# A change to a kernel

A Trainium2 kernel in Tile. Each change is traced through the code before it is run; then its result is given, and at the end why.

## The inputs

From the reference program:

~~~python
D_MODEL = 1024
BATCH = 1
SEQ = 256
DEPTH = 1
HEAD_DIM = 64
ROPE_DIMS = HEAD_DIM // 4
ROPE_THETA = 500000.0
NORM_EPS = 1e-6
NEG_INF = -1e30
NSA_HEADS = 8
NSA_KV_GROUPS = 2
NSA_Q_PER_KV = NSA_HEADS // NSA_KV_GROUPS
CMP_BLOCK = 32
CMP_STRIDE = 16
CMP_HIDDEN = 256
SLC_BLOCK = 64
SLC_TOPN = 16
FORCE_SCORE = 1e3
WIN = 512
NSA_QBLOCK = 64
DIL_PATTERNS = ((128, 1), (512, 4), (2048, 16))
DIL_GROUPS = len(DIL_PATTERNS)
DIL_HEADS_PER_GROUP = 4
DIL_WIDTH = DIL_HEADS_PER_GROUP * HEAD_DIM
DIL_BLOCK = 128
NSA_Q_COLS = NSA_HEADS * HEAD_DIM
NSA_KV_COLS = NSA_KV_GROUPS * HEAD_DIM
NSA_GATE_COLS = 3 * NSA_HEADS
DIL_COLS = DIL_GROUPS * 3 * DIL_WIDTH
MERGE_COLS = 2 * D_MODEL
IN_COLS = NSA_Q_COLS + 6 * NSA_KV_COLS + NSA_GATE_COLS + DIL_COLS + MERGE_COLS
PEER_HEADS = 8
PEER_NKEYS = 128
PEER_TOPK = 16
PEER_QDIM = 128
PEER_N_EXPERTS = PEER_NKEYS ** 2
PEER_CHUNK = 128
kernel_name = "hybrid_nsa_dilated_peer_block"
_drawn_inputs = setup_inputs
def setup_inputs(seed: int = 0) -> dict:
    key = jax.random.key(seed)
    ks = jax.random.split(key, 24)
    f32 = jnp.float32
    def nrm(k, shape, scale):
        return jax.random.normal(k, shape, f32) * scale
    def gain(k, shape):
        return 1.0 + 0.02 * jax.random.normal(k, shape, f32)
    flat = CMP_BLOCK * HEAD_DIM
    nsa_w = NSA_HEADS * HEAD_DIM
    return {
        "x": nrm(ks[0], (BATCH, SEQ, D_MODEL), 1.0),
        "norm1_g": gain(ks[1], (D_MODEL,)),
        "w_in": nrm(ks[2], (D_MODEL, IN_COLS), D_MODEL ** -0.5),
        "nsa_q_norm": gain(ks[3], (HEAD_DIM,)),
        "nsa_k_norm": gain(ks[4], (3, HEAD_DIM)),
        "cmp_pe_k": nrm(ks[5], (CMP_BLOCK, HEAD_DIM), 0.1),
        "cmp_w1_k": nrm(ks[6], (flat, CMP_HIDDEN), flat ** -0.5),
        "cmp_w2_k": nrm(ks[7], (CMP_HIDDEN, HEAD_DIM), CMP_HIDDEN ** -0.5),
        "cmp_pe_v": nrm(ks[8], (CMP_BLOCK, HEAD_DIM), 0.1),
        "cmp_w1_v": nrm(ks[9], (flat, CMP_HIDDEN), flat ** -0.5),
        "cmp_w2_v": nrm(ks[10], (CMP_HIDDEN, HEAD_DIM), CMP_HIDDEN ** -0.5),
        "dil_q_norm": gain(ks[11], (DIL_GROUPS, HEAD_DIM)),
        "dil_k_norm": gain(ks[12], (DIL_GROUPS, HEAD_DIM)),
        "w_up_nsa": nrm(ks[13], (nsa_w, D_MODEL), nsa_w ** -0.5),
        "w_up_dil": nrm(ks[14], (DIL_WIDTH, D_MODEL), DIL_WIDTH ** -0.5),
        "w_o": nrm(ks[15], (D_MODEL, D_MODEL), D_MODEL ** -0.5),
        "norm2_g": gain(ks[16], (D_MODEL,)),
        "peer_wq": nrm(ks[17], (D_MODEL, PEER_HEADS * PEER_QDIM), D_MODEL ** -0.5),
        "peer_subkeys": nrm(ks[18], (2, PEER_NKEYS, PEER_QDIM // 2), (PEER_QDIM // 2) ** -0.5),
        "peer_u": nrm(ks[19], (PEER_N_EXPERTS, D_MODEL), D_MODEL ** -0.5),
        "peer_v": nrm(ks[20], (PEER_N_EXPERTS, D_MODEL), PEER_HEADS ** -0.5),
    }
def setup_inputs(seed=0):
    import zlib
    import numpy as np
    out = dict(_drawn_inputs(seed))
    spreads = {}
    factors = {'norm1_g': 3.621,
     'nsa_q_norm': 6.065,
     'nsa_k_norm': 7.173,
     'cmp_pe_k': 4.306,
     'dil_q_norm': 6.74,
     'dil_k_norm': 7.067,
     'cmp_pe_v': 6.56,
     'norm2_g': 6.858}
    for name, (base, spread) in spreads.items():
        noise = np.random.default_rng([zlib.crc32(name.encode()), seed]).standard_normal(out[name].shape)
        drawn = base * np.exp(spread * noise) if base else spread * noise
        out[name] = __import__('jax').numpy.asarray(drawn.astype(out[name].dtype))
    for name, factor in factors.items():
        out[name] = (out[name] * factor).astype(out[name].dtype)
    return out
~~~

## The kernel

This version passes the check below. Parts that the changes do not touch are left out, as marked.

~~~python
import numpy as np
from contextlib import ExitStack
import concourse.bass as bass
import concourse.tile as tile
from concourse import mybir
from concourse.masks import make_identity
from concourse._compat import with_exitstack
F32 = mybir.dt.float32
F32R = mybir.dt.float32r
BF16 = mybir.dt.bfloat16
F16 = mybir.dt.float16
I32 = mybir.dt.int32
U32 = mybir.dt.uint32
AF = mybir.ActivationFunctionType
OP = mybir.AluOpType
AX = mybir.AxisListType
PSUM = bass.MemoryType.PSUM
S, D, HD = 256, 1024, 64
KT = D // 128
NT = S // 128
NCMP = (S - 32) // 16 + 1
# ... lines 22 to 24 left out
NH, NK, TOPK = 8, 128, 16
LIMS = (4, 8, 12, 16)
def _runs(lim):
    out = []
    for a in range(lim):
        n = lim // (a + 1)
        if out and out[-1][2] == n:
            out[-1][1] += 1
        else:
            out.append([a, 1, n])
    return out
RUNS = {lim: _runs(lim) for lim in LIMS}
NPAIR = {lim: sum(r * n for _, r, n in RUNS[lim]) for lim in LIMS}
# ... lines 38 to 43 stand in the diff
        self.chains = []
        self.n = 0
    def add(self, gen, prio=0, delay=0.0):
        self.n += 1
        self.chains.append([self.now + delay, prio, self.n, gen])
    def _step(self, c):
        try:
            pe, wait = next(c[3])
        except StopIteration:
            self.chains.remove(c)
            return
        self.now += pe
        c[0] = self.now + wait
    def poll(self):
        while True:
# ... lines 59 to 61 left out
            self._step(min(r, key=lambda c: (c[1], c[2])))
# ... lines 63 to 66 left out
    def drain(self):
        while self.chains:
            self.now = max(self.now, min(c[0] for c in self.chains))
            self.poll()
@with_exitstack
def tile_hybrid_nsa_dilated_peer(ctx, tc, x, win, wgate, consts, gains, gcols, n1g, n2g, pe, w1, w2, wun, wud, wo, wq, subk,
                                 cpos, pu, pv, out):
    nc = tc.nc
    ctx.enter_context(tc.manual_schedule())
    const = ctx.enter_context(tc.tile_pool(name="const", bufs=1))
    keep = ctx.enter_context(tc.tile_pool(name="keep", bufs=1))
    ring = ctx.enter_context(tc.tile_pool(name="ring", bufs=3))
    RAW, GT = 4, 4
    od = Order()
    items = [win[i] for i in range(12)]
    for i in range(8):
# ... lines 83 to 89 stand in the diff
        while st["load"] < min(n, len(items)):
            i = st["load"]
            t = ring.tile([128, 1024], F32, name="raw", bufs=RAW)
            nc.sync.dma_start(t, items[i])
            raws[i] = t
            st["load"] += 1
    def hi_to(n):
        while st["hi"] < min(n, len(items)):
            i = st["hi"]
            load_to(i + 1)
            his[i] = ring.tile([128, 1024], F32R, name="hi", bufs=4)
            nc.scalar.activation(his[i], raws[i], AF.Copy)
            st["hi"] += 1
    def lo_to(n):
        while st["lo"] < min(n, len(items)):
            i = st["lo"]
            hi_to(i + 1)
            lo = ring.tile([128, 1024], F32R, name="lo")
            nc.vector.tensor_tensor(lo, raws.pop(i), his[i], op=OP.subtract)
            parts[i] = (his.pop(i), lo)
            st["lo"] += 1
            load_to(i + 1 + RAW)
    def flush():
        fs, after[:] = list(after), []
        for f in fs:
            f()
    def take(ahead=3):
        i = st["use"]
        st["use"] += 1
        flush()
        hi_to(i + ahead + 1)
        lo_to(i + ahead)
        return parts.pop(i)
    def mm3(ps, s_, m_, first, last):
        nc.tensor.matmul(ps, s_[0], m_[0], start=first, stop=False, skip_group_check=True)
        nc.tensor.matmul(ps, s_[0], m_[1], start=False, stop=False, skip_group_check=True)
        nc.tensor.matmul(ps, s_[1], m_[0], start=False, stop=last, skip_group_check=True)
    def sl(part, a, n):
        return part[0][:, a:a + n], part[1][:, a:a + n]
    psTr = ctx.enter_context(tc.tile_pool(name="psTr", bufs=2, space=PSUM))
    psP = ctx.enter_context(tc.tile_pool(name="psP", bufs=2, space=PSUM))
    qctx = ExitStack()
    psQ = qctx.enter_context(tc.tile_pool(name="psQ", bufs=2, space=PSUM))
    xctx = ExitStack()
    xpool = xctx.enter_context(tc.tile_pool(name="xp", bufs=1))
    x1 = xpool.tile([128, NT, D], F32, name="x1")
    nc.sync.dma_start(x1[:, 0, :], x[0])
    nc.sync.dma_start(x1[:, 1, :], x[1])
    g1 = const.tile([128, KT], F32, name="g1")
    nc.scalar.dma_start(g1, n1g)
    load_to(RAW)
    mctx = ExitStack()
    mconst = mctx.enter_context(tc.tile_pool(name="mconst", bufs=1))
# ... lines 143 to 146 left out
    nc.sync.dma_start(gn, bass.AP(tensor=gains.tensor, offset=gains.offset, ap=[[0, 128], [HD, 10], [1, 16]]))
    gcol = mconst.tile([128, 10], F32, name="gcol")
    nc.sync.dma_start(gcol, gcols)
    wg = mconst.tile([128, KT, 24], F32, name="wg")
# ... lines 151 to 155 left out
    mhalf = const.tile([128, 1], F32, name="mhalf")
    nc.vector.memset(mhalf, -0.5)
    ident = const.tile([128, 128], F32, name="ident")
    make_identity(nc, ident)
# ... lines 160 to 166 left out
    def rms_rstd(pool, ss, n, width, tag):
        p = ss.shape[0]
        m = pool.tile([128, n], F32, name=tag + "m")
        nc.vector.tensor_scalar(m[:p], ss, 1.0 / width, EPS, op0=OP.mult, op1=OP.add)
        r = pool.tile([128, n], F32, name=tag + "r")
        nc.gpsimd.tensor_tensor(r[:p], m[:p], mhalf[:p, 0:1].to_broadcast([p, n]), op=OP.pow)
        return r[:p]
    def norm_T(pool, src, gain, banks_, fill, first, tag):
        dst_h = keep.tile([128, KT, S], F32R, name="T_h")
        dst_l = keep.tile([128, KT, S], F32R, name="T_l")
        dg = pool.tile([128, NT, 128], F32, name="diag", bufs=1)
        ss = pool.tile([128, NT, 2], F32, name="nss")
        m = pool.tile([128, NT, 2], F32, name="nm")
        h = [slice(0, 512), slice(512, 1024)]
        xg = src if banks_ is None else pool.tile([128, NT, D], F32, name="xg", bufs=1)
        for t in range(NT):
            junk = pool.tile([128, D], BF16, name="njunk", bufs=1)
            mt = m[:, t, 0:1]
            if banks_ is None:
                nc.scalar.activation(junk, src[:, t], AF.Square, accum_out=ss[:, t, 0:1])
                nc.vector.tensor_scalar(mt, ss[:, t, 0:1], EPS * D, None, op0=OP.add)
            else:
                for d in range(2):
                    nc.vector.tensor_tensor(src[:, t, h[d]], src[:, t, h[d]], banks_[t][d], op=OP.add)
                    nc.scalar.activation(junk[:, h[d]], src[:, t, h[d]], AF.Square, accum_out=ss[:, t, d:d + 1])
                nc.vector.tensor_tensor(xg[:, t, h[0]], src[:, t, h[0]], gain[:, h[0]], op=OP.mult)
                nc.vector.scalar_tensor_tensor(mt, ss[:, t, 0:1], EPS * D, ss[:, t, 1:2], op0=OP.add, op1=OP.add)
# ... lines 194 to 197 left out
        ps = [pl.tile([128, 2, S], F32, name=nm) for nm, pl in ((tag, first), (tag, first), ("tr", psTr), ("tr", psTr))]
# ... lines 199 to 218 left out
    mix = cx.enter_context(tc.tile_pool(name="mix", bufs=1))
    work = cx.enter_context(tc.tile_pool(name="work", bufs=2))
    warm = psTr.tile([128, 128], F32, name="tr")
    for _ in range(24):
# ... lines 223 to 228 left out
    tok = lambda T, k, t: (T[0][:, k, t * 128:(t + 1) * 128], T[1][:, k, t * 128:(t + 1) * 128])
# ... lines 230 to 287 left out
    def blocks(p):
        for kv in range(2):
            xp = work.tile([128, 16, 2, NCMP], F32, name="xp", bufs=1)
            for g in range(2):
                for l2 in range(2):
                    rows = slice(g * 64, g * 64 + 64)
                    v = p[rows, kv, l2:l2 + 1]
                    src = bass.AP(tensor=v.tensor, offset=v.offset, ap=[list(v.ap[0]), [2, 16], [16, NCMP]])
                    nc.vector.tensor_tensor(xp[l2 * 64:l2 * 64 + 64, :, g, :], src,
                                            pes[rows, kv, l2::2].unsqueeze(2).to_broadcast([64, 16, NCMP]), op=OP.add)
            xs = mix.tile([128, 16, 32 + NG], F32R, name="xs%d" % kv)
# ... lines 299 to 304 left out
    XP = []
    NG, BLK = 2 * NCMP, 4000
    sel = mconst.tile([32 + NG, NG], F32, name="sel")
    nc.gpsimd.tensor_tensor(sel, ident[0:32 + NG, 0:NG], ident[0:32 + NG, 32:32 + NG], op=OP.add)
    def rope(q4, at, bt, nh, np_):
        T = q4.shape[1]
        a = work.tile([128, T, nh, 16], F32, name="ra")
# ... lines 312 to 328 left out
        nc.vector.tensor_tensor(q, s8, r.unsqueeze(2).to_broadcast([128, 8, HD]), op=OP.mult)
# ... lines 330 to 334 left out
        tp = psTr.tile([128, 2, S], F32, name="tr")
# ... lines 336 to 345 left out
    def f_gate():
        p = psP.tile([128, NT, 2, 24], F32, name="pj")
        for t in range(NT):
            for k in range(KT):
# ... lines 350 to 352 left out
                nc.tensor.matmul(p[:, t, 0, :], l, wgs[:, k, 0, :], start=False, stop=(k == KT - 1),
                                 skip_group_check=True)
# ... lines 355 to 363 left out
    def f_cmp():
        p = psQ.tile([32 + NG, 2, 256], F32, name="pv")
        for kv in range(2):
            for q in range(4):
                w = take()
                for l in range(4):
                    lp = q * 4 + l
                    xs = XP[kv][:, lp, :]
# ... lines 372 to 380 left out
        p = psTr.tile([128, 2, 2, NG], F32, name="tr")
# ... lines 382 to 387 left out
        p = psQ.tile([NCMP, 2, 2, HD], F32, name="pv")
# ... lines 389 to 404 left out
        tp = psTr.tile([128, NCMP], F32, name="tr")
# ... lines 406 to 414 left out
    def stats(key, nh):
        if key not in stat:
            stat[key] = tuple(mix.tile([128, nh], F32, name="%s_%s_%d" % ((n,) + key)) for n in ("mx", "nm", "den"))
# ... lines 418 to 421 left out
    class Unit:
        def __init__(u, key, t, heads, nh, need, qf, kf, vf, masks, fin, cmp_=False):
            u.key, u.t, u.heads, u.nh, u.need = key, t, heads, nh, need
            u.qf, u.kf, u.vf, u.masks, u.fin, u.cmp = qf, kf, vf, masks, fin, cmp_
# ... lines 426 to 430 left out
                sp = psQ.tile([128, n, NCMP], F32, name="S")
# ... lines 432 to 442 left out
            sp = psQ.tile([128, n, nk * 128], F32, name="S")
# ... lines 444 to 462 left out
                tp = psTr.tile([NCMP, n, 128], F32, name="tr")
# ... lines 464 to 469 left out
            tp = psTr.tile([128, n, nk, 128], F32, name="tr")
# ... lines 471 to 479 left out
        def pv(u):
            if u.key not in banks:
                banks[u.key] = psQ.tile([128, u.nh, HD], F32, name="pv")
# ... lines 483 to 522 left out
    for t in range(NT):
        for br in (1, 2):
            per = 4 // (t + 1)
            for a in range(0, 8, 2 * per):
                for par in range(2):
                    last = a + 2 * per == 8 and par == 1
# ... lines 529 to 542 left out
    def dil_out(t, g, po):
# ... lines 544 to 560 left out
        nc.vector.tensor_reduce(zs, zz.rearrange("p g h -> p h g"), op=OP.add, axis=AX.X)
        nc.vector.reciprocal(zs, zs)
        nc.vector.tensor_tensor(w, w, zs.unsqueeze(1).to_broadcast([128, 3, 4]), op=OP.mult)
        for i in range(3):
            cb = w[:, i, :].unsqueeze(2).to_broadcast([128, 4, HD])
            dst = yD[:, t] if i == 0 else work.tile([128, 4, HD], F32, name="dtmp")
            nc.vector.tensor_tensor(dst, dpo[t, i], cb, op=OP.mult)
            if i:
                nc.vector.tensor_tensor(yD[:, t], yD[:, t], dst, op=OP.add)
    dil_units = []
    for t in range(NT):
        for g in range(3):
            for par in range(2):
                dil_units.append(Unit(
# ... lines 575 to 579 left out
    def q_sink(i):
        def f(tp):
            nc.scalar.activation(qT[:, 2 * i:2 * i + 2, :], tp, AF.Copy, scale=gcol[:, 0:1])
            have.add("qT%d" % i)
        return f
    def k_sink(tp):
        for kind in range(2):
            rows = slice(kind * 64, kind * 64 + 64)
            gc = gcol[rows, 2 + kind:3 + kind]
            nc.scalar.activation(kT[0:64, kind], tp[rows], AF.Copy, scale=gc)
            nc.vector.tensor_scalar(kT[64:128, kind], tp[rows], gc, None, op0=OP.mult)
        have.add("kT")
    def d_sink(dst, g, nm, gid):
        def f(tp):
            nc.scalar.activation(dst[:, g], tp, AF.Copy, scale=gcol[:, gid:gid + 1])
            have.add("%s%d" % (nm, g))
        return f
    def copy_to(dst, nm):
        def f(p):
            nc.scalar.activation(dst, p, AF.Copy)
            have.add(nm)
        return f
    heads = lambda gains_, sink: (lambda p: od.add(c_heads(p, gains_, sink), -1))
    od.fill(f_proj(heads([0], q_sink(0))))
    od.fill(f_proj(heads([0], q_sink(1))))
    after.append(gate_weights)
# ... lines 606 to 609 left out
    od.add(lane(nsa_units + dil_units), 0)
    cmp_ = f_cmp()
    def dil_pieces():
        for g in range(3):
            yield from f_proj(heads([4 + g], d_sink(dqT, g, "dq", 4 + g)))
            yield from f_proj(heads([7 + g], d_sink(dkT, g, "dk", 7 + g)))
            yield from f_proj(copy_to(vD[:, :, g, :], "dv%d" % g))
    def with_cmp_first():
        d = dil_pieces()
        yield next(d)
        yield next(d)
        for i in range(8):
            yield next(cmp_)
            if i == 7:
                next(cmp_, None)
            yield next(d)
        yield from d
# ... lines 627 to 631 left out
    def t_split(srcs, dst, k0, scale=1.0):
        p = psTr.tile([128, 2, S], F32, name="tr")
        for j in range(2):
            for t in range(NT):
                nc.tensor.transpose(p[:, j, t * 128:(t + 1) * 128], srcs(t, j), ident)
        nc.scalar.activation(dst[0][:, k0:k0 + 2, :], p, AF.Copy, scale=scale)
        nc.vector.scalar_tensor_tensor(dst[1][:, k0:k0 + 2, :], p, scale, dst[0][:, k0:k0 + 2, :],
                                       op0=OP.mult, op1=OP.subtract)
    def ysrc(k0):
        def f(t, j):
            k = k0 + j
            v = yN[:, t, 2 * k:2 * k + 2, :] if k < 4 else yD[:, t, 2 * (k - 4):2 * (k - 4) + 2, :]
            return v.rearrange("p h d -> p (h d)")
# ... lines 645 to 648 left out
    def f_up_nsa():
        for c in range(4):
            if c == 3:
                od.drain()
                t_split(ysrc(4), yT, 4)
            w = take()
            p = psP.tile([128, NT, 256], F32, name="pj")
            for t in range(NT):
                for k in range(4):
                    mm3(p[:, t, :], tok(yT, k, t), sl(w, k * 256, 256), k == 0 and t == 0, k == 3)
            v = sig[:, :, 0, c * 256:(c + 1) * 256]
            after.append(lambda p=p, v=v: nc.vector.scalar_tensor_tensor(v, v, 1.0, p, op0=OP.add, op1=OP.mult))
            yield 2616
    od.fill(f_up_nsa())
    flush()
# ... lines 664 to 671 stand in the diff
        for k in range(2):
            mm3(p, tok(yT, 4 + k, t), sl(w, k * 512, 512), k == 0, k == 1)
        cs = slice(d * 512, (d + 1) * 512)
        v = sig[:, t, 1, cs]
        nc.vector.scalar_tensor_tensor(v, v, 1.0, p, op0=OP.add, op1=OP.mult)
# ... lines 677 to 683 stand in the diff
    for t in range(NT):
        up_dil(0, w, t)
    w = take()
    up_dil(1, w, 0)
    m_split(0)
    up_dil(1, w, 1)
    for k in range(2, KT, 2):
        m_split(k)
        for j in ((0, 1), (2, 3), (4,))[k // 2 - 1]:
            w = take()
            for t in range(NT):
                w_o(j, w, t)
    wl = [take(3 - i) for i in range(3)]
    for t in range(NT):
        for j in range(3):
            w_o(KT - 3 + j, wl[j], t)
    def next_split(t):
# ... lines 701 to 707 stand in the diff
    A1 = big.tile([128, 96, S], F32, name="A1")
    tp_ = ctx.enter_context(tc.tile_pool(name="tp", bufs=2))
    iotah = tp_.tile([128, NK], F16, name="iotah", bufs=1)
    eT = tp_.tile([128, S, 2, 2], F16, name="eT", bufs=1)
    gT = tp_.tile([128, S, 2, 2], F16, name="gT", bufs=1)
    tctx = ExitStack()
    tk = tctx.enter_context(tc.tile_pool(name="tk", bufs=1))
    sub = tk.tile([128, NK], F32, name="sub")
    nc.scalar.dma_start(sub, subk)
    iota = tk.tile([128, 4, NK], F32, name="s", bufs=2)[:, 0, :]
    nc.gpsimd.iota(iota, pattern=[[1, NK]], base=0, channel_multiplier=0, allow_small_or_imprecise_dtypes=True)
    nc.vector.tensor_copy(iotah, iota)
    qs = tk.tile([128, NH, S], F32, name="qs")
    cps = tk.tile([128, cpos.shape[1]], F32, name="cps")
    nc.scalar.dma_start(cps, bass.AP(tensor=cpos.tensor, offset=cpos.offset, ap=[[0, 128], [1, cpos.shape[1]]]))
    A2 = []
    def Ae(e, n, t0=0, t1=S):
        return A1[:, e:e + n, t0:t1] if e < 96 else A2[0][:, e - 96:e - 96 + n, t0:t1]
    def cols_mm(p):
        w = take()
        for k in range(KT):
            mm3(p, sl(w, k * 128, 128), (hn[0][:, k, :], hn[1][:, k, :]), k == 0, k == KT - 1)
    for h in range(0, NH, 2):
        p = psP.tile([128, 2, S], F32, name="pj")
        for j in range(2):
            cols_mm(p[:, j, :])
        nc.scalar.activation(qs[:, h:h + 2, :], p, AF.Copy)
    FMIN = -3.0e38
    def select(t):
        ts_ = slice(t * 128, (t + 1) * 128)
        vals = tk.tile([128, NH, 2, 16], F32, name="vals")
        idx = tk.tile([128, NH, 2, 16], U32, name="idx")
        for h in range(0, NH, 4):
            for c in range(2):
                p = psTr.tile([128, 4, NK], F32, name="tr")
                for j in range(4):
                    nc.tensor.matmul(p[:, j, :], qs[c * 64:c * 64 + 64, h + j, ts_], sub[c * 64:c * 64 + 64, :],
                                     start=True, stop=True)
                s = tk.tile([128, 4, NK], F32, name="s", bufs=2)
                nc.scalar.activation(s, p, AF.Copy)
                yield 0
                g = [(vals[:, h + j, c, :], idx[:, h + j, c, :], s[:, j, :]) for j in range(4)]
                for half in range(2):
# ... lines 751 to 753 left out
                    yield 800
                    for v, i, sv in g:
                        nc.vector.max_index(i[:, a], v[:, a], sv)
                    yield 800
                    if half == 0:
                        for v, i, sv in g:
                            nc.vector.match_replace(out=sv, in_to_replace=v[:, a], in_values=sv, imm_value=FMIN)
                        yield 800
        idf = tk.tile([128, NH, 2, 16], F32, name="idf")
        nc.vector.tensor_copy(idf, idx)
        nc.vector.tensor_scalar(idf[:, :, 0, :], idf[:, :, 0, :], float(NK), None, op0=OP.mult)
        cand = tk.tile([128, NH, NCAND], F32, name="cand")
        codes = []
        def pairs(dst, src, eng, runs):
            o = 0
            for a, na, n in runs:
                eng.tensor_tensor(dst[:, :, o:o + na * n].rearrange("p h (a b) -> p h a b", b=n),
                                  src[:, :, 0, a:a + na].unsqueeze(3).to_broadcast([128, NH, na, n]),
                                  src[:, :, 1, 0:n].unsqueeze(2).to_broadcast([128, NH, na, n]), op=OP.add)
                o += na * n
        pairs(cand, vals, nc.vector, RUNS[16])
        for lim in LIMS:
            code = tk.tile([128, NH, NPAIR[lim]], F32, name="code%d" % lim)
            pairs(code, idf, nc.gpsimd, RUNS[lim])
            codes.append(code)
        yield 1500
        sc = tk.tile([128, NH, 16], F32, name="sc%d" % t)
        ci = tk.tile([128, NH, 16], U32, name="ci")
        for h0 in range(0, NH, 4):
            for half in range(2):
# ... lines 784 to 788 left out
                yield 1000
                if half == 0:
                    for h in range(h0, h0 + 4):
                        nc.vector.match_replace(out=cand[:, h, :], in_to_replace=sc[:, h, a], in_values=cand[:, h, :],
                                                imm_value=FMIN)
                    yield 500
# ... lines 795 to 798 left out
        for i, lim in enumerate(LIMS):
# ... lines 800 to 802 left out
        for job in jobs + [None]:
            if job:
# ... lines 805 to 807 left out
                oh = tk.tile([128, 800], F32, name="oh", bufs=2)[:, :hn_ * 4 * n].rearrange(
                    "p (h k c) -> p h k c", h=hn_, k=4)
                hs = slice(h0, h0 + hn_)
                nc.vector.tensor_tensor(oh, cps[:, o:o + n].unsqueeze(1).unsqueeze(1).to_broadcast(sh),
                                        cf[:, hs, lim - 4:lim].unsqueeze(3).to_broadcast(sh), op=OP.is_equal)
                nc.gpsimd.tensor_tensor(oh, oh, codes[i][:, hs, :].unsqueeze(2).to_broadcast(sh), op=OP.mult)
                yield 60 + hn_ * 4 * n * 1.05
            if prev:
                i, lim, h0, hn_, o_ = prev
                nc.vector.tensor_reduce(ef[:, h0:h0 + hn_, lim - 4:lim], o_, op=OP.add, axis=AX.X)
                yield 60 + hn_ * 4 * NPAIR[lim] * 1.05
            prev = job + (oh,) if job else None
        flat = lambda z: z.rearrange("p h k -> p (h k)")
        ei = tk.tile([128, NH * 16], I32, name="ei")
# ... lines 822 to 828 stand in the diff
        cm = tk.tile([128, NH], F32, name="cm")
        nc.vector.tensor_copy(cm, sc[:, :, 0])
        nc.vector.tensor_tensor(sc, sc, cm.unsqueeze(2).to_broadcast([128, NH, 16]), op=OP.subtract)
        nc.scalar.activation(sc, sc, AF.Exp)
        yield 1500
        den = tk.tile([128, NH], F32, name="den")
        nc.vector.tensor_reduce(den, sc, op=OP.add, axis=AX.X)
        nc.vector.reciprocal(den, den)
        nc.vector.tensor_scalar(den, den, GSCALE, None, op0=OP.mult)
        nc.vector.tensor_tensor(sc, sc, den.unsqueeze(2).to_broadcast([128, NH, 16]), op=OP.mult)
        yield 1200
        g = sc.rearrange("p h k -> p (h k)")
        p = psTr.tile([128, 4, 128], F32, name="tr")
        for j, z in enumerate((e1, e2, g)):
            nc.tensor.transpose(p[:, j, :], z, ident)
        twice = lambda z: z.unsqueeze(2).to_broadcast([128, 128, 2])
        for i in range(2):
            nc.scalar.activation(eT[:, ts_, i, :], twice(p[:, i, :]), AF.Copy)
        nc.scalar.activation(gT[:, ts_, 0, :], twice(p[:, 2, :]), AF.Copy)
        nc.vector.tensor_tensor(gT[:, ts_, 1, :], twice(p[:, 2, :]), gT[:, ts_, 0, :], op=OP.subtract)
        yield 300
    prog = {"T": 0, "C": 0}
    def one_hots(t0):
        o1 = tp_.tile([128, GT, NK], F16, name="oh1", bufs=3)
        eq = tp_.tile([128, GT, NK], F16, name="eq", bufs=1)
        o2 = tp_.tile([128, GT, 2, NK], F16, name="oh2", bufs=3)
        pairs_ = lambda z: z.rearrange("p t (e two) -> p t e two", two=2)
        sh = [128, GT, NK // 2, 2]
        io = iotah.rearrange("p (e two) -> p e two", two=2).unsqueeze(1).to_broadcast(sh)
        for i, o in enumerate((o1, eq)):
            nc.vector.tensor_tensor(pairs_(o), io, eT[:, t0:t0 + GT, i, :].unsqueeze(2).to_broadcast(sh), op=OP.is_equal)
        sh = [128, GT, 2, NK // 2, 2]
# ... lines 861 to 872 stand in the diff
        for lo_, hi_ in ((0, 96), (96, 128)):
            m = min(max(C, lo_), hi_)
            if m > lo_:
                av = Ae(lo_, m - lo_, t0, t0 + GT)
# ... lines 877 to 883 stand in the diff
            nc.scalar.activation(Ae(e, 2, T, S), p[:, :, T:], AF.Gelu_apprx_tanh)
        if T:
            tmp = tp_.tile([128, 2, S], F32, name="w0")
            nc.scalar.activation(tmp[:, :, :T], p[:, :, :T], AF.Gelu_apprx_tanh)
# ... lines 888 to 908 stand in the diff
                gate_evac(t0, p)
            q_ps[:] = ps
            t0 = next(groups, None)
            if t0 is None:
# ... lines 913 to 919 stand in the diff
                try:
                    state["budget"] -= next(sel)
                except StopIteration:
                    state["sel"] = True
                    open_a2()
                    break
        else:
# ... lines 927 to 932 stand in the diff
    for e in range(NK):
        if e % 2 == 0:
            p = psP.tile([128, 2, S], F32, name="pj")
        if e == 96:
            for _ in sel:
                pass
            state["sel"] = True
            open_a2()
        cols_mm(p[:, e % 2, :])
        if e % 2 == 0 and pend is not None:
            u_evac(*pend)
        vector_work()
        if e % 2:
# ... lines 946 to 982 stand in the diff
def _consts():
    p = np.arange(128)[:, None]
    k = np.arange(128)[None, :]
    z = lambda ok: np.where(ok, 0.0, NEG)
    m = [z(k <= p), z(k >= p)]
    for dil in (4, 16):
        m += [z((k <= p) & ((p - k) % dil == 0)), z((p - k) % dil == 0)]
    half = 8
    inv = (np.float32(ROPE_THETA) ** (-(np.arange(half, dtype=np.float32) * np.float32(2.0) / np.float32(16)))).astype(np.float32)
    def tab(pos):
        ang = (pos.astype(np.float32)[:, None] * inv[None, :]).astype(np.float32)
        c, s = np.cos(ang), np.sin(ang)
        return np.concatenate([c, c], 1), np.concatenate([-s, s], 1)
    t0, t1 = tab(np.arange(128)), tab(np.arange(128, 256))
    ce = np.arange(128) * 16 + 31
    tc_ = tab(ce)
    cend = ce[:NCMP]
    tt = np.arange(128)[:, None]
    cm = [z(cend[None, :] <= tt + 128 * t) for t in range(2)]
    cv = [(tt + 128 * t >= 31).astype(np.float32) for t in range(2)]
    return np.ascontiguousarray(np.concatenate(m + [t0[0], t1[0], t0[1], t1[1], tc_[0], tc_[1]] + cm + cv, 1), dtype=np.float32)
def _positions():
    flat = {}
    for a, rows, n in RUNS[16]:
        for r in range(rows):
            for b in range(n):
                flat[a + r, b] = len(flat)
    return np.array([[flat[a + r, b] for lim in LIMS for a, rows, n in RUNS[lim] for r in range(rows)
                      for b in range(n)]], np.float32)
def _prepare(i):
    c = np.ascontiguousarray
# ... lines 1014 to 1016 left out
    for n, k in (("q", 512), ("kc", 128), ("vc", 128), ("ks", 128), ("vs", 128), ("kw", 128), ("vw", 128),
                 ("gate", 24), ("dil", 2304), ("mg", 2048)):
        col[n] = np.arange(o, o + k)
        o += k
    order = np.concatenate([col["q"], col["ks"][:64], col["kw"][:64], col["ks"][64:], col["kw"][64:],
                            col["vs"], col["vw"], col["kc"], col["vc"],
                            col["dil"], col["mg"]])
    def chunks(m, n):
        r = m.shape[0] // 128
        return c(m.reshape(r, 128, n, m.shape[1] // n).transpose(2, 1, 0, 3)).reshape(n, 128, -1)
    def halves(m):
        n = m.shape[0]
        return c(m.reshape(n, 128, 2, 1024).transpose(0, 2, 1, 3)).reshape(2 * n, 128, 1024)
    pe = np.stack([np.concatenate([z.T, z.T], 0) for z in (i["cmp_pe_k"], i["cmp_pe_v"])], 1)
# ... lines 1031 to 1036 stand in the diff
        "win": halves(chunks(w[:, order], 22)),
        "wgate": c(w[:, col["gate"]].reshape(KT, 128, 24).transpose(1, 0, 2)),
        "consts": _consts(),
        "gains": c(gains),
        "gcols": c(np.concatenate([gains.T, gains.T], 0)),
        "n1g": c(i["norm1_g"].reshape(KT, 128).T),
        "n2g": c(i["norm2_g"]),
        "pe": c(pe),
        "w1": c(w1),
        "w2": c(w2),
        "wun": chunks(i["w_up_nsa"], 4),
        "wud": chunks(i["w_up_dil"], 2),
        "wo": i["w_o"].reshape(KT, 128, D),
# ... lines 1050 to 1057 stand in the diff
    import concourse.bacc as _bacc
    from concourse.bass_utils import run_bass_kernel_spmd as _run
    nc = _bacc.Bacc("TRN2", target_bir_lowering=False, num_devices=1)
    data = _prepare({k: np.asarray(v) for k, v in inputs.items()})
    arrays, args = {}, []
    for name in _INS:
        a = np.ascontiguousarray(data[name])
        arrays[f"in_{name}_dram"] = a
        args.append(nc.dram_tensor(f"in_{name}_dram", a.shape, mybir.dt.from_np(a.dtype), kind="ExternalInput").ap())
    args.append(nc.dram_tensor("out_0_dram", (NT, 128, D), F32, kind="ExternalOutput").ap())
    with tile.TileContext(nc) as tc:
        tile_hybrid_nsa_dilated_peer(tc, *args)
    r = _run(nc, [arrays], core_ids=[0])
    return np.asarray(r.results[0]["out_0_dram"]).reshape(1, S, D)
~~~

## The check

Each version is built for the chip and then run in the instruction-level simulator with its race detector on. The run must end, and the outputs must be finite and agree with the reference within bounds. A version can fail by a data race, a semaphore race, a deadlock, NaN or inf, wrong values, a read of memory that it has not written, or a refusal by the build. The simulator fills memory that was never written with NaN and refuses most reads of bytes that still belong to an earlier tile. Tile gives a tile its slot at its first write; tiles of one tag take their slots in the order in which the code first writes them, while other ready work may be reordered; a deadlock over slots is found when the kernel is built. The race detector takes semaphore waits and drains, with what follows from them, as order. Queue order serves between TensorE's matmuls and transposes, except in the row-tile case below; on another engine it does not order a compute instruction's write after an earlier compute instruction's read, whatever the distance. It also counts as data races, when nothing orders them, two engines on one PSUM bank and 32-partition quadrant, reads included; two matmuls from different row tiles of one tiling mode into one bank and quadrant; and two Pool instructions in which different Q7 cores both read or both write the same 16 partitions, the cores being counted from each operand's start partition. A wait on an engine's compute instruction covers its earlier compute instructions. Most reads of SBUF or PSUM bytes last written under another tensor's name are refused, padding included.

## Change 1, to the kernel above

~~~diff
--- before.py
+++ after.py
@@ -38,6 +38,11 @@
 OPAIR = {lim: sum(NPAIR[x] for x in LIMS if x < lim) for lim in LIMS}
 NCAND = NPAIR[16]
 GSCALE = 2.0 ** 14
+PRE, POST = 14, 2
+ND = PRE + POST
+NW = NK - ND
+S1, CAP0, CAPC = 17, 70, 93
+KEY, PAD = 32768.0, NW * 128.0
 class Order:
     def __init__(self):
         self.now = 0.0
@@ -83,7 +88,11 @@
         items += [w1[i], win[12 + i]]
     items += [win[i] for i in range(20, 44)] + [wun[i] for i in range(4)] + [wud[i] for i in range(2)]
     items += [wo[i] for i in range(KT)] + [wq[i] for i in range(NH)]
-    items += [pu[i] for i in range(NK)] + [pv[i] for i in range(NK)]
+    v_col = lambda i: pv[i * 128:(i + 1) * 128]
+    items += [pu[i] for i in range(NK)] + [v_col(i) for i in range(PRE)]
+    dram = ctx.enter_context(tc.tile_pool(name="dram", bufs=1, space=bass.MemoryType.DRAM))
+    x1d = dram.tile([NT, 128, D], F32, name="x1d")
+    ad = dram.tile([NW * 128 + 1, S], F32, name="ad")
     st = {"load": 0, "hi": 0, "lo": 0, "use": 0}
     raws, his, parts, after = {}, {}, {}, []
     def load_to(n):
@@ -664,8 +673,9 @@
     qctx.close()
     g2 = work.tile([128, D], F32, name="g2", bufs=1)
     nc.scalar.dma_start(g2, bass.AP(tensor=n2g.tensor, offset=n2g.offset, ap=[[0, 128], [1, D]]))
-    psV = ctx.enter_context(tc.tile_pool(name="psV", bufs=1, space=PSUM))
-    acc = [[psV.tile([128, 512], F32, name="acc%d%d" % (t, d)) for d in range(2)] for t in range(NT)]
+    octx = ExitStack()
+    psO = octx.enter_context(tc.tile_pool(name="psO", bufs=1, space=PSUM))
+    acc = [[psO.tile([128, 512], F32, name="acc%d%d" % (t, d)) for d in range(2)] for t in range(NT)]
     mT = (keep.tile([128, KT, S], F32R, name="T_h"), keep.tile([128, KT, S], F32R, name="T_l"))
     def up_dil(d, w, t):
         p = psP.tile([128, 512], F32, name="pj")
@@ -677,7 +687,7 @@
         nc.vector.tensor_tensor(sig[:, t, 0, cs], sig[:, t, 0, cs], v, op=OP.add)
     def w_o(k, w, t):
         for d in range(2):
-            mm3(acc[t][d], tok(mT, k, t), sl(w, d * 512, 512), k == 0, False)
+            mm3(acc[t][d], tok(mT, k, t), sl(w, d * 512, 512), k == 0, k == KT - 1)
     def m_split(k):
         t_split(lambda t, j: sig[:, t, 0, (k + j) * 128:(k + j + 1) * 128], mT, k, 0.5)
     w = take()
@@ -701,7 +711,13 @@
         lo_to(st["use"] + min(t, 1) + 1)
         hi_to(st["use"] + 2)
     hn = norm_T(work, x1, g2, acc, next_split, psP, "pj")
+    for t in range(NT):
+        nc.sync.dma_start(x1d[t], x1[:, t, :])
     cx.close()
+    octx.close()
+    gctx = ExitStack()
+    psG = gctx.enter_context(tc.tile_pool(name="psG", bufs=1, space=PSUM))
+    used = psG.tile([128, NT, NK], F32, name="used")
     mctx.close()
     xctx.close()
     big = ctx.enter_context(tc.tile_pool(name="big", bufs=1))
@@ -822,7 +838,9 @@
         nc.vector.tensor_copy(ei, flat(ef))
         ej, e1, e2 = flat(ci).bitcast(I32), flat(cf), flat(ef)
         nc.vector.tensor_scalar(ej, ei, 7, None, op0=OP.logical_shift_right)
+        nc.vector.tensor_tensor(ej, ej, ei, op=OP.add)
         nc.vector.tensor_scalar(ei, ei, NK - 1, None, op0=OP.bitwise_and)
+        nc.vector.tensor_scalar(ej, ej, NK - 1, None, op0=OP.bitwise_and)
         nc.vector.tensor_copy(e1, ej)
         nc.vector.tensor_copy(e2, ei)
         yield 600
@@ -861,12 +879,23 @@
         nc.vector.tensor_tensor(o2.rearrange("p t i (e two) -> p t i e two", two=2), pairs_(eq).unsqueeze(2).to_broadcast(sh),
                                 gT[:, t0:t0 + GT].unsqueeze(3).to_broadcast(sh), op=OP.mult)
         return o1, o2
-    def gate_mm(oh):
-        p = psTr.tile([128, GT, NK], F32, name="tr")
+    def gate_mm(t0, oh):
+        p = psG.tile([128, GT, NK], F32, name="gp", bufs=3)
         for j in range(GT):
             for i in range(2):
                 nc.tensor.matmul(p[:, j, :], oh[0][:, j, :], oh[1][:, j, i, :], start=(i == 0), stop=(i == 1))
+            nc.tensor.matmul(used[:, t0 // 128, :], oh[0][:, j, :], oh[1][:, j, 0, :], start=(t0 == 0 and j == 0),
+                             stop=(t0 == S - GT and j == GT - 1), skip_group_check=True)
         return p
+    writes = []
+    def a_write(e, n, t0, t1):
+        def f():
+            nc.sync.dma_start(ad[(e - ND) * 128:(e - ND + n) * 128, t0:t1].rearrange("(e p) t -> p e t", p=128), Ae(e, n, t0, t1))
+        writes.append(f)
+    def some_writes(n):
+        fs, writes[:] = writes[:n], writes[n:]
+        for f in fs:
+            f()
     def gate_evac(t0, p):
         pt = p.rearrange("p t e -> p e t")
         C = prog["C"]
@@ -877,7 +906,11 @@
                 nc.vector.scalar_tensor_tensor(av, pt[:, lo_:m, :], 1.0 / GSCALE, av, op0=OP.mult, op1=OP.mult)
             if hi_ > m:
                 nc.scalar.activation(Ae(m, hi_ - m, t0, t0 + GT), pt[:, m:hi_, :], AF.Copy, scale=1.0 / GSCALE)
-        prog["T"] = t0 + GT
+        T = prog["T"] = t0 + GT
+        if T % 128 == 0:
+            n = 4 if T < S else 8
+            for e in range(ND, C, n):
+                a_write(e, min(n, C - e), T - 128, T)
     def u_evac(e, p):
         T = prog["T"]
         if T < S:
@@ -888,21 +921,24 @@
             av = Ae(e, 2, 0, T)
             nc.vector.tensor_tensor(av, av, tmp[:, :, :T], op=OP.mult)
         prog["C"] = e + 2
+        if e >= ND and T >= 128:
+            a_write(e, 2, 0, T - T % 128)
     def picks():
         for t in range(NT):
             yield from select(t)
     def open_a2():
         if not A2:
             tctx.close()
-            big2 = ctx.enter_context(tc.tile_pool(name="big2", bufs=1))
+            big2 = bctx.enter_context(tc.tile_pool(name="big2", bufs=1))
             A2.append(big2.tile([128, 32, S], F32, name="A2"))
+    bctx = ExitStack()
     sel = picks()
     state = {"sel": False, "budget": 0.0, "owed": 0.0}
     groups = iter(range(0, S, GT))
     q_oh, q_ps = [], []
     def groups_step(n):
         for _ in range(n):
-            ps = [(t0, gate_mm(oh)) for t0, oh in q_oh[:1]] if len(q_oh) == 2 or state.get("end") else []
+            ps = [(t0, gate_mm(t0, oh)) for t0, oh in q_oh[:1]] if len(q_oh) == 2 or state.get("end") else []
             if ps:
                 q_oh.pop(0)
             for t0, p in q_ps:
@@ -913,7 +949,68 @@
                 state["end"] = True
             else:
                 q_oh.append((t0, one_hots(t0)))
+    idx = {}
+    def lists():
+        fl = tp_.tile([128, NT, NK], F32, name="oh1", bufs=3)
+        nc.vector.tensor_scalar(fl, used, 0.0, None, op0=OP.is_gt)
+        yield 300
+        kk = tp_.tile([128, 2, NK], F32, name="oh1", bufs=3)
+        di = tp_.tile([128, 2, 128], F32, name="oh1", bufs=3)
+        idm = tp_.tile([128, 2, 128], F32, name="eq", bufs=1)
+        nc.gpsimd.iota(idm[:, 0, :], pattern=[[128, 128]], base=-int(PAD) - ND * 128, channel_multiplier=1,
+                       allow_small_or_imprecise_dtypes=True)
+        nc.gpsimd.tensor_copy(di, ident.unsqueeze(1).to_broadcast([128, 2, 128]))
+        cols = lambda z: z[:, ND:NK]
+        u0, u1, ids = cols(fl[:, 0, :]), cols(fl[:, 1, :]), cols(idm[:, 0, :])
+        k, s_ = kk[:, 0, :NW], kk[:, 1, :NW]
+        nc.vector.tensor_scalar(k, u0, -2.0, 1.0, op0=OP.mult, op1=OP.add)
+        nc.vector.tensor_tensor(k, k, u1, op=OP.mult)
+        nc.vector.scalar_tensor_tensor(k, u0, 3.0, k, op0=OP.mult, op1=OP.add)
+        yield 550
+        nc.vector.scalar_tensor_tensor(s_, k, 0.5, ids, op0=OP.is_gt, op1=OP.mult)
+        nc.vector.tensor_scalar(k, k, PAD / KEY, KEY, op0=OP.add, op1=OP.mult)
+        nc.vector.tensor_tensor(k, k, s_, op=OP.add)
+        yield 550
+        for level in range(2):
+            for r in range(0, NW, 8):
+                nc.vector.max(s_[:, r:r + 8], k)
+                if r + 8 < NW:
+                    nc.vector.match_replace(out=k, in_to_replace=s_[:, r:r + 8], in_values=k, imm_value=PAD)
+                yield 380
+            if level == 0:
+                p = psTr.tile([128, NW], F32, name="tr")
+                d2 = di.rearrange("p a b -> p (a b)")
+                for j in range(16):
+                    o = (128 - 5 * j) % 128
+                    nc.tensor.matmul(p[:, j:NW:16], d2[:, o:o + 128], s_[:, j:NW:16], start=True, stop=True)
+                nc.scalar.activation(k, p, AF.Copy)
+                yield 1500
+        ei = tp_.tile([128, 4, 128], I32, name="eT", bufs=1)
+        idx["a"], idx["v"] = ei[:, 0, :], ei[:, 1, :]
+        nc.vector.tensor_copy(ei[:, 2, :NW], s_)
+        nc.vector.tensor_scalar(ei[:, 0, :NW], ei[:, 2, :NW], int(KEY) - 1, None, op0=OP.bitwise_and)
+        nc.vector.tensor_scalar(ei[:, 1, :NW], ei[:, 0, :NW], ND * 128, NK * 128 - 1, op0=OP.add, op1=OP.min)
+        yield 550
+        c = fl[:, 0, 0:1]
+        nc.vector.tensor_scalar(c, s_[:, CAPC:CAPC + 1], PAD + 0.5, None, op0=OP.is_gt)
+        nc.vector.scalar_tensor_tensor(c, s_[:, CAP0:CAP0 + 1], 2.0 * KEY, c, op0=OP.is_ge, op1=OP.add)
+        nc.vector.scalar_tensor_tensor(c, s_[:, S1 - 1:S1], 3.0 * KEY, c, op0=OP.is_lt, op1=OP.add)
+        p = psTr.tile([1, 1], F32, name="tr")
+        nc.tensor.matmul(p, c, mhalf, start=True, stop=True)
+        nc.vector.tensor_scalar(ei[0:1, 3, 0:1], p, -0.25, None, op0=OP.is_lt)
+        idx["more"] = ei[0:1, 3, 0:1]
+        yield 300
+    mk = lists()
+    def list_work(ns):
+        state["lists"] = state.get("lists", 0.0) + ns
+        while mk_on and state["lists"] > 0:
+            try:
+                state["lists"] -= next(mk)
+            except StopIteration:
+                mk_on.clear()
+    mk_on = [True]
     def vector_work():
+        some_writes(1)
         if not state["sel"]:
             state["budget"] += SEL_NS
             while state["budget"] > 0:
@@ -927,6 +1024,8 @@
             state["owed"] += RATE
             n = int(state["owed"])
             state["owed"] -= n
+            if state.get("end") and not q_oh and not q_ps:
+                list_work(1200)
             groups_step(n)
     SEL_NS, RATE = 1450, 0.87
     pend = None
@@ -946,37 +1045,135 @@
             pend = (e - 1, p)
     while not (state.get("end") and not q_oh and not q_ps):
         groups_step(1)
+        some_writes(1)
     ws = {}
-    def w_split(c):
+    def w_split(a, key):
         wh = tp_.tile([128, 2, S], F32R, name="w0")
         wl = tp_.tile([128, 2, S], F32R, name="oh2", bufs=3)
-        a = Ae(2 * c, 2)
         nc.scalar.activation(wh, a, AF.Copy)
         nc.vector.tensor_tensor(wl, a, wh, op=OP.subtract)
-        ws[c] = (wh, wl)
-    w_split(0)
+        ws[key] = (wh, wl)
+    w_split(Ae(0, 2), 0)
     u_evac(*pend)
-    def v_mm(e, t, v, d, last):
+    if not idx and state.get("lists") is None:
+        list_work(1)
+    gctx.close()
+    psV = ctx.enter_context(tc.tile_pool(name="psV", bufs=1, space=PSUM))
+    acc = [[psV.tile([128, 512], F32, name="acc%d%d" % (t, d)) for d in range(2)] for t in range(NT)]
+    begun = set()
+    def v_mm(w, j, t, v, d, last=False):
         ts_ = slice(t * 128, (t + 1) * 128)
         for n, (w_, v_) in enumerate(((0, 0), (0, 1), (1, 0))):
-            nc.tensor.matmul(acc[t][d], ws[e // 2][w_][:, e % 2, ts_], v[v_][:, d * 512:(d + 1) * 512],
-                             start=False, stop=last and n == 2, skip_group_check=True)
-    for e in range(0, NK - 2):
-        if e % 2 == 0:
-            w_split(e // 2 + 1)
+            nc.tensor.matmul(acc[t][d], w[w_][:, j, ts_], v[v_][:, d * 512:(d + 1) * 512],
+                             start=(t, d) not in begun, stop=last and n == 2, skip_group_check=True)
+            begun.add((t, d))
+    def fetch(s_, v, a):
+        for o, src, z in ((v, pv, idx["v"]), (a, ad, idx["a"])):
+            nc.gpsimd.indirect_dma_start(out=o, out_offset=None, in_=src,
+                                         in_offset=bass.IndirectOffsetOnAxis(ap=z[:, s_:s_ + 1], axis=0))
+    class Slots:
+        NV = 5
+        def __init__(u, seq, pool):
+            u.seq, u.pool = seq, pool
+            u.n = {"v": 0, "hi": 0, "lo": 0, "w": 0}
+            u.raw, u.a, u.hi, u.part, u.w = {}, {}, {}, {}, {}
+        def gather(u, n):
+            while u.n["v"] < min(n, len(u.seq)):
+                i = u.n["v"]
+                s_ = u.seq[i][0]
+                if i % 2 == 0:
+                    u.a[i // 2] = u.pool.tile([128, 2, S], F32, name="ag", bufs=3)
+                    if i + 1 == len(u.seq):
+                        nc.vector.memset(u.a[i // 2][:, 1, :], 0.0)
+                u.raw[i] = u.pool.tile([128, 1024], F32, name="vg", bufs=u.NV)
+                fetch(s_, u.raw[i], u.a[i // 2][:, i % 2, :])
+                u.n["v"] += 1
+        def split(u, hi, lo, w):
+            while u.n["w"] < min(w, (len(u.seq) + 1) // 2):
+                c = u.n["w"]
+                w_split(u.a.pop(c), "s")
+                u.w[c] = ws.pop("s")
+                u.n["w"] += 1
+            while u.n["hi"] < min(hi, len(u.seq)):
+                i = u.n["hi"]
+                u.hi[i] = ring.tile([128, 1024], F32R, name="hi", bufs=4)
+                nc.scalar.activation(u.hi[i], u.raw[i], AF.Copy)
+                u.n["hi"] += 1
+            while u.n["lo"] < min(lo, len(u.seq)):
+                i = u.n["lo"]
+                t = ring.tile([128, 1024], F32R, name="lo")
+                nc.vector.tensor_tensor(t, u.raw.pop(i), u.hi[i], op=OP.subtract)
+                u.part[i] = (u.hi.pop(i), t)
+                u.n["lo"] += 1
+                u.gather(min(i + 1 + u.NV, 2 * u.n["w"] + 6))
+        def step(u, i):
+            u.gather(min(i + u.NV, 2 * u.n["w"] + 6))
+            u.split(i + 4, i + 3, i // 2 + 2)
+            v = u.part.pop(i)
+            for t in u.seq[i][1]:
+                for d in range(2):
+                    v_mm(u.w[i // 2], i % 2, t, v, d)
+        def run(u):
+            for i in range(len(u.seq)):
+                yield u.step(i)
+    one = [(s_, (0,)) for s_ in range(S1)] + [(s_, (1,)) for s_ in range(CAP0, CAPC)]
+    two = [(s_, (0, 1)) for s_ in range(S1, CAP0)]
+    seq = sorted([((i + 0.5) / len(z), z[i]) for z in (one, two) for i in range(len(z))])
+    main = None
+    def open_slots():
+        bctx.close()
+        gat = ctx.enter_context(tc.tile_pool(name="gat", bufs=1))
+        m = Slots([z for _, z in seq], gat)
+        m.gather(5)
+        return m, gat
+    zero = tp_.tile([128, 2, S], F32, name="w0")
+    nc.gpsimd.memset(zero[0:1], 0.0)
+    nc.sync.dma_start(ad[NW * 128:NW * 128 + 1, :], zero[0:1, 0, :])
+    for e in range(PRE):
+        if e % 2 == 0 and e + 2 < PRE:
+            w_split(Ae(e + 2, 2), e // 2 + 1)
+        some_writes(1)
+        list_work(1000)
+        if main is None and not writes and not mk_on:
+            main, gat = open_slots()
         v = take()
         for t in range(NT):
             for d in range(2):
-                v_mm(e, t, v, d, False)
-    v = [take(), take()]
+                v_mm(ws[e // 2], e % 2, t, v, d)
+    if main is None:
+        some_writes(len(writes))
+        list_work(1e9)
+        main, gat = open_slots()
+    for i, _ in enumerate(main.run()):
+        if i == 20:
+            more = nc.values_load(idx["more"], min_val=0, max_val=1,
+                                  skip_runtime_bounds_check_because="a comparison gives 0 or 1")
+    items += [v_col(PRE + i) for i in range(POST)]
+    v = [take(1), take(1)]
     xs = []
     for t in range(NT):
         xs.append(ring.tile([128, 1024], F32, name="raw", bufs=RAW))
-        nc.sync.dma_start(xs[t], x[t])
+        nc.sync.dma_start(xs[t], x1d[t])
+    rv, ra = gat.tile([128, 1024], F32, name="vg", bufs=5), gat.tile([128, 2, S], F32, name="ag", bufs=3)
+    rp = [ring.tile([128, 1024], F32R, name="hi", bufs=4), ring.tile([128, 1024], F32R, name="lo")]
+    rw = [tp_.tile([128, 2, S], F32R, name="w0"), tp_.tile([128, 2, S], F32R, name="oh2", bufs=3)]
+    with tc.If(more > 0, preferred_fallthrough_block=False):
+        for s_ in range(NW):
+            tiles = [t for t, a, b in ((0, 0, CAP0), (1, S1, CAPC)) if not a <= s_ < b]
+            if tiles:
+                fetch(s_, rv, ra[:, 0, :])
+                nc.scalar.activation(rp[0], rv, AF.Copy)
+                nc.vector.tensor_tensor(rp[1], rv, rp[0], op=OP.subtract)
+                nc.scalar.activation(rw[0][:, 0, :], ra[:, 0, :], AF.Copy)
+                nc.vector.tensor_tensor(rw[1][:, 0, :], ra[:, 0, :], rw[0][:, 0, :], op=OP.subtract)
+                for t in tiles:
+                    for d in range(2):
+                        v_mm(rw, 0, t, rp, d)
+    w_split(Ae(PRE, 2), PRE // 2)
     for t in range(NT):
         for d in range(2):
             for i in range(2):
-                v_mm(NK - 2 + i, t, v[i], d, i == 1)
+                v_mm(ws[PRE // 2], i, t, v[i], d, i == 1)
             o = xs[t][:, d * 512:(d + 1) * 512]
             nc.vector.tensor_tensor(o, o, acc[t][d], op=OP.add)
             (nc.sync if d == 0 else nc.scalar).dma_start(out[t, :, d * 512:(d + 1) * 512], o)
@@ -1031,6 +1228,8 @@
     w1 = np.concatenate([z.reshape(4, 4, 128, 256).transpose(0, 2, 1, 3).reshape(4, 128, 1024)
                          for z in (i["cmp_w1_k"], i["cmp_w1_v"])])
     w2 = np.stack([z.reshape(2, 128, HD).transpose(1, 0, 2) for z in (i["cmp_w2_k"], i["cmp_w2_v"])], 1)
+    e2 = np.arange(NK)[:, None]
+    rows = (np.arange(128)[None, :] - e2) % 128 * NK + e2
     gains = np.concatenate([i["nsa_q_norm"][None], i["nsa_k_norm"], i["dil_q_norm"], i["dil_k_norm"]], 0)
     return {
         "x": i["x"].reshape(NT, 128, D),
@@ -1050,8 +1249,8 @@
         "wq": chunks(i["peer_wq"], 8),
         "cpos": _positions(),
         "subk": c(i["peer_subkeys"].transpose(0, 2, 1).reshape(128, NK)),
-        "pu": c(i["peer_u"].reshape(128, NK, KT, 128).transpose(1, 3, 2, 0)).reshape(NK, 128, D),
-        "pv": c(i["peer_v"].reshape(128, NK, D).transpose(1, 0, 2)),
+        "pu": c(i["peer_u"][rows].reshape(NK, 128, KT, 128).transpose(0, 3, 2, 1)).reshape(NK, 128, D),
+        "pv": c(i["peer_v"][rows].reshape(NK * 128, D)),
     }
 _INS = ["x", "win", "wgate", "consts", "gains", "gcols", "n1g", "n2g", "pe", "w1", "w2", "wun", "wud", "wo", "wq", "subk", "cpos", "pu", "pv"]
 def kernel(**inputs):
~~~

### Trace

1. The hunks in order.
- Constants: `PRE, POST = 14, 2`, `ND` = 16, `NW` = 112, `S1, CAP0, CAPC = 17, 70, 93`, `KEY` = 32768, `PAD` = 14336.
- `items` keeps 14 `pv` columns. New DRAM tiles: `x1d` [2,128,1024] and `ad` [14337,256].
- `acc` moves to `psO` (4 banks), and `w_o` now stops its group.
- `x1` is stored to `x1d`; `psO` closes; `psG` opens with `used` [128,2,128].
- `select`: `ej` becomes (e1+e2)&127.
- `gate_mm` moves to tag `gp` (3 banks) and adds matmuls into `used`; `a_write` stores A into `ad`.
- `gate_evac` and `u_evac` queue those stores; `big2` goes under `bctx`.
- `lists` builds the slot indices in tags `oh1`, `eq`, `eT`, `tr`.
- The tail: `psV`, `Slots` gathers (`ag`, `vg`), a pad row, an `If`, the residual from `x1d`.
- `_prepare` permutes the rows of `pu` and `pv`.

2. Do the PSUM banks fit? `psTr` 2 + `psP` 2 stay open. Beside them stand in turn `psO` 4, then `psG` with `used` (1 KiB, one bank) + `gp` 3×(4×128×4 = 2048 B), then `psV` 4. Each phase totals 8.

3. Is `used` accumulated correctly? Only `t0 == 0 and j == 0` has `start=True`. The Trainium skill, "PSUM — Partial Sum Buffer", states that this clears the bits of the whole bank on the written quadrants. At `t0` = 128 the first matmul into columns 128..255 therefore overwrites, and later ones add. No other group shares that bank. For the new `acc`, `begun` gives each bank one start, at e = 0.

4. Does the permutation agree on both sides? `rows[e2,p] = ((p-e2)%128)*128 + e2`, so p = (e1+e2)%128. In the kernel `ej = (ei>>7) + ei` is at most 127+16383, exact in fp32, and `&127` gives (e1+e2)%128 since 128·e1 vanishes. The add comes before `ei` is masked.

5. Is every row of `ad` written before a gather? At T = 128 `gate_evac` queues columns 16..C for tokens 0..127. Later `u_evac` calls queue `(e, 2, 0, T - T%128)`. At T = 256 columns 16..C follow for tokens 128..255; a final `u_evac(126)` at T = 256 writes 0..256. C is even and the groups start at 16 in steps of 4 or 8, so none crosses 96, where `Ae` changes tile. The pad row 14336 comes from `zero[0:1,0,:]` after the memset. `open_slots` requires `not writes`, so all stores are issued before `bctx.close()` and before the first `fetch`.

6. Do the keys decode? For (u0,u1) = (1,0), (1,1), (0,1), (0,0), k is 3, 2, 1, 0. `ids` = 128·(e−16) + p − PAD. A used key is k·32768 + row with row ≤ 14335; an unused key is PAD. `(k+0.4375)*32768` is exact. `& 32767` returns the row, or 14336 for a pad. The v index is row+2048, and a pad gives min(16384, 16383), in bounds and multiplied by a zero row of `ad`.

7. Does the rotation between the two sort levels keep each key once? Columns `j:NW:16` give 7 columns for each j = 0..15, 112 in all. `d2[:, o:o+128]` with o ≤ 123 lies within 256 columns and is a permutation matrix. Each matmul has `start=True`, which clears bits but leaves the earlier columns' data. Keys below 2^17 need the fp32 matmul to be exact through 0/1 weights; the Trainium skill does not say how fp32 operands are passed. The key carries the full row, so moving it between partitions is harmless.

8. Is the coverage complete? Tile 0 gets slots 0..69 and tile 1 gets 17..92. `c` flags a used slot 93, a class ≥2 key at slot 70, or a class <3 key at slot 16. In the `If`, tile 0 gets slots 70..111 and tile 1 gets 0..16 and 93..111, the exact complement. Dense columns 0..13 run in the PRE loop and 14, 15 at the end, from `A1`, which stays open.

9. Do the slots of `oh1` and `eT` cycle? `fl`, `kk`, `di` take the three `oh1` slots once `q_oh` is empty, and no later `oh1` tile exists. `idm` follows the last `eq`, and `ei` (2048 B, the size of `eT`) follows the last `one_hots`. The `iota` and the `di` copy write different tiles with equal partition starts.

10. Do the `Slots` rings run? `seq` has 17+23+53 = 93 entries. `gather(5)` fills `vg` 0..4 and `ag` 0..2. Step 0 splits w0, w1, hi 0..3, lo 0..2, and gathers up to index 7; raw 5 reuses raw 0's slot after lo 0, and `ag` 3 follows the split of `ag` 0. `w0` has 2 slots: `zero` is written after `wh0` and read only by its DMA, so `wh1` can follow. At i = 92 the odd half of `ag` 46 is memset before `w_split` reads it whole.

11. What do the two last takes hold? `take(1)` with use = N runs `hi_to(N+2)` and `lo_to(N+1)`; the second adds lo N+1. Two `hi` and two `lo` tiles stay live until the last matmuls. `raw` N and N+1 are released after lo, so `xs` fits in 4 slots. `rp` needs one of 4 `hi` and one of 3 `lo` slots; both are free once step 92 ends.

12. The `If` block holds the first writes of `rv`, `ra`, `rp`, `rw`, while their `tile()` calls stand outside. Their slots belong to tiles whose readers all precede the `If`. Inside, `ra[:,0,:]` and `rw[.][:,0,:]` are written before they are read, and half 1 is never read. After the block, `w_split(Ae(14,2))` takes `w0` and `oh2` slots: `w0` alternates between w46, `rw[0]`, then this tile in w46's slot, whose readers are done. Skipping the block leaves nothing unwritten that later lines read. How the builder orders a skipped block's slots is not printed.

13. Are the new operands legal? Pool instructions and DMAs touch only SBUF and DRAM. `is_gt` on `used` and `is_lt` on `p` each take one PSUM input. Bitwise operations are I32 to I32; add and min share one arithmetic instruction. The gathers copy F32 to F32. `gat` takes 5×4096 + 3×2048 = 26624 B after `big2` frees 32768 B.

14. Is the residual right? `norm_T` adds `acc` into `x1` in place, `x1d` stores it before `xctx.close()`, and the end adds the fresh `acc` to `x1d`. Pool close order is `cx`, `octx`, then `gctx` opened before `mctx` and `xctx` close, in a different memory.

15. No printed line leads to a failure. The riskiest new access is the indirect gather from `ad`, closed by `not writes` before `open_slots`, by the pad row store, and by `& (KEY-1)`. Remaining risks are a builder refusal around the `If` and exactness of the key matmul. The forecast is a pass.

Verdict before the run: it passes the check (chance of passing: 62 in 100).

### Result

The version passed the check. It also gave the right result on a Trainium2 chip.

## Why change 1 passed

A near version deadlocked:

~~~text
DeadlockException: Deadlock detected!
Tile hi_12053 (needed by I-12006, BassTileConditionalBlock from kernel.py::1155) is waiting for a slot of tag 'hi' (without tag= or offset=, a tile's tag is its name) of pool 'ring' (bufs=4); only 2 of that tag's slots are held (by hi_11992, hi_11996), but this control-flow block can't start until as many are free as its body uses.
If the tiles on a line above must be live at the same time, raise bufs= for their tag or give some of them another tag.
  line 1254, in kernel: with tile.TileContext(nc) as tc:
~~~

From that version to this one (the hunks that bear on the fault; 8 others are left out):

~~~diff
--- before.py
+++ after.py
@@ -1153,8 +1155,19 @@
         xs.append(ring.tile([128, 1024], F32, name="raw", bufs=RAW))
         nc.sync.dma_start(xs[t], x1d[t])
+    rv, ra = gat.tile([128, 1024], F32, name="vg", bufs=5), gat.tile([128, 2, S], F32, name="ag", bufs=3)
+    rp = [ring.tile([128, 1024], F32R, name="hi", bufs=4), ring.tile([128, 1024], F32R, name="lo")]
+    rw = [tp_.tile([128, 2, S], F32R, name="w0"), tp_.tile([128, 2, S], F32R, name="oh2", bufs=3)]
     with tc.If(more > 0, preferred_fallthrough_block=False):
-        rest = [(s_, (1,)) for s_ in range(S1)] + [(s_, (0,)) for s_ in range(CAP0, CAPC)]
-        for _ in Slots(rest + [(s_, (0, 1)) for s_ in range(CAPC, NW)], gat).run():
-            pass
+        for s_ in range(NW):
+            tiles = [t for t, a, b in ((0, 0, CAP0), (1, S1, CAPC)) if not a <= s_ < b]
+            if tiles:
+                fetch(s_, rv, ra[:, 0, :])
+                nc.scalar.activation(rp[0], rv, AF.Copy)
+                nc.vector.tensor_tensor(rp[1], rv, rp[0], op=OP.subtract)
+                nc.scalar.activation(rw[0][:, 0, :], ra[:, 0, :], AF.Copy)
+                nc.vector.tensor_tensor(rw[1][:, 0, :], ra[:, 0, :], rw[0][:, 0, :], op=OP.subtract)
+                for t in tiles:
+                    for d in range(2):
+                        v_mm(rw, 0, t, rp, d)
     w_split(Ae(PRE, 2), PRE // 2)
     for t in range(NT):
~~~

The weak place is the `tc.If(more > 0, ...)` block. `v = [take(1), take(1)]` leaves two `hi` and two `lo` tiles live until the `v_mm(ws[PRE // 2], ...)` calls after the block. That leaves 2 of 4 `hi` slots and 1 of 3 `lo` slots.

The deciding rule comes from the message: a control-flow block cannot start until as many slots of a tag are free as its body uses, less those that tiles used in the body already hold.

In the near version the body ran `Slots(rest + ...)`, with the constants printed here over 17 + 23 + 19 = 59 entries. By the `Slots` class printed here (the near version's own copy is not shown), it made a new `hi` tile for each entry, four ahead at `u.split(i + 4, ...)`. The message names hi_11992 and hi_11996 as holders, likely the two `take(1)` tiles. They are released only after the block, so I-12006 waits for ever.

This version creates `rp = [ring.tile(..., name="hi", bufs=4), ring.tile(..., name="lo")]` once, with `rv`, `ra` and `rw`. All 59 trips rewrite the same tiles, so the body needs one slot per tag, and at least one is free in each.

The main `Slots` run uses the same rings safely because it stands outside any block and before the two takes. A shortage of `lo` slots in the near version is likely but not run.

The trace in hindsight. Steps 11 and 12 decided it: two `hi` and two `lo` tiles held, one slot of each needed by `rp`.

Step 12 rested on unprinted builder behaviour. The result settles that the build accepts this `If`. Step 15 ranked the gather from `ad` as the riskiest access and named a builder refusal around the `If` only among the remaining risks, while the near run failed at the slots of the `If`. Step 10 left out the `tmp` tile of tag `w0` that `u_evac(*pend)` makes between `wh0` and `zero`. It is released after its multiply, so the finding stands. Step 14 rested partly on left-out lines of `norm_T`.

The chip run settles the fp32 key matmul for these inputs. No run shows whether `more` was 1.

To carry over. When a change adds a `tc.If` block, count for each pool tag the tiles that stay live across the block without being used in it and the slots that its body uses; the sum must not exceed `bufs`.
